# A change to a kernel

A Trainium2 kernel in Tile. Each change is traced through the code before it is run; then its result is given, and at the end why.

## The inputs

From the reference program:

~~~python
D_MODEL = 1024
BATCH = 1
SEQ = 1024
DEPTH = 1
DEC_BATCH = 8
DEC_SEQ = 16
PAST_LEN = 256
CHUNK = 64
HA = 8
DH = 64
H_IDX = 8
D_IDX = 64
TOPK_MAX = 256
Q_BLOCK = 128
NUM_BUCKETS = 32
MAX_DISTANCE = 128
HB = 4
DK = 128
DV = 128
CONV_B = 4
D_FF = 2816
CONV_F = 3
D_PLE = 256
EPS = 1e-6
NEG = -1e30
WA = HA * DH
WB_K = HB * DK
WB_V = HB * DV
C_CONV_B = 2 * WB_K + WB_V
SPLITS = [WA, WA, WA, H_IDX * D_IDX, D_IDX, H_IDX, WB_K, WB_K, WB_V, WB_V, HB, HB, D_MODEL, D_MODEL]
D_IN = sum(SPLITS)
kernel_name = 'hybrid_dsa_gdn_stream'
_drawn_inputs = setup_inputs
def setup_inputs(seed: int = 0) -> dict:
    key = jax.random.key(seed)
    ks = jax.random.split(key, 32)
    nrm = jax.random.normal
    f32 = jnp.float32
    inp = {}
    inp['x_prompt'] = nrm(ks[0], (BATCH, SEQ, D_MODEL), f32)
    inp['x_sample'] = nrm(ks[1], (DEC_BATCH, DEC_SEQ, D_MODEL), f32)
    inp['p_prompt'] = nrm(ks[2], (DEPTH, BATCH, SEQ, D_PLE), f32)
    inp['p_sample'] = nrm(ks[3], (DEPTH, DEC_BATCH, DEC_SEQ, D_PLE), f32)
    inp['cache_k'] = nrm(ks[4], (DEPTH, DEC_BATCH, PAST_LEN, HA, DH), f32)
    inp['cache_v'] = nrm(ks[5], (DEPTH, DEC_BATCH, PAST_LEN, HA, DH), f32)
    inp['cache_kidx'] = nrm(ks[6], (DEPTH, DEC_BATCH, PAST_LEN, D_IDX), f32)
    inp['state_gdn'] = 0.1 * nrm(ks[7], (DEPTH, DEC_BATCH, HB, DK, DV), f32)
    inp['state_gdn_conv'] = nrm(ks[8], (DEPTH, DEC_BATCH, CONV_B - 1, C_CONV_B), f32)
    inp['state_ffn_conv'] = nrm(ks[9], (DEPTH, DEC_BATCH, CONV_F - 1, D_FF), f32)
    inp['norm_mix'] = 1.0 + 0.05 * nrm(ks[10], (DEPTH, D_MODEL), f32)
    inp['w_in'] = nrm(ks[11], (DEPTH, D_MODEL, D_IN), f32) * D_MODEL ** -0.5
    inp['conv_b'] = nrm(ks[12], (DEPTH, CONV_B, C_CONV_B), f32) * CONV_B ** -0.5
    inp['a_log'] = jnp.log(jax.random.uniform(ks[13], (DEPTH, HB), f32, 1.0, 16.0))
    dt = jax.random.uniform(ks[14], (DEPTH, HB), f32, 0.001, 0.1)
    inp['dt_bias'] = jnp.log(jnp.expm1(dt))
    inp['norm_gdn'] = 1.0 + 0.05 * nrm(ks[15], (DEPTH, DV), f32)
    inp['w_proj_a'] = nrm(ks[16], (DEPTH, WA, D_MODEL), f32) * WA ** -0.5
    inp['w_proj_b'] = nrm(ks[17], (DEPTH, WB_V, D_MODEL), f32) * WB_V ** -0.5
    inp['w_out'] = nrm(ks[18], (DEPTH, D_MODEL, D_MODEL), f32) * D_MODEL ** -0.5
    inp['norm_ffn'] = 1.0 + 0.05 * nrm(ks[19], (DEPTH, D_MODEL), f32)
    inp['w_up'] = nrm(ks[20], (DEPTH, D_MODEL, 2 * D_FF), f32) * D_MODEL ** -0.5
    inp['conv_ffn'] = nrm(ks[21], (DEPTH, CONV_F, D_FF), f32) * CONV_F ** -0.5
    inp['w_down'] = nrm(ks[22], (DEPTH, D_FF, D_MODEL), f32) * D_FF ** -0.5
    inp['norm_ple'] = 1.0 + 0.05 * nrm(ks[23], (DEPTH, D_MODEL), f32)
    inp['w_ple'] = nrm(ks[24], (DEPTH, D_PLE, D_MODEL), f32) * D_PLE ** -0.5
    inp['w_ple_gate'] = nrm(ks[25], (DEPTH, D_MODEL, D_MODEL), f32) * D_MODEL ** -0.5
    inp['rel_bias'] = 0.5 * nrm(ks[26], (NUM_BUCKETS, HA), f32)
    inp['norm_final'] = 1.0 + 0.05 * nrm(ks[27], (D_MODEL,), f32)
    return inp
def setup_inputs(seed=0):
    import zlib
    import numpy as np
    out = dict(_drawn_inputs(seed))
    spreads = {}
    factors = {'norm_gdn': 3.545, 'norm_ple': 21.838}
    for name, (base, spread) in spreads.items():
        noise = np.random.default_rng([zlib.crc32(name.encode()), seed]).standard_normal(out[name].shape)
        drawn = base * np.exp(spread * noise) if base else spread * noise
        out[name] = __import__('jax').numpy.asarray(drawn.astype(out[name].dtype))
    for name, factor in factors.items():
        out[name] = (out[name] * factor).astype(out[name].dtype)
    return out
~~~

## The kernel

This version passes the check below. Parts that the changes do not touch are left out, as marked.

~~~python
import math
from contextlib import ExitStack
import concourse.bass as bass
import concourse.tile as tile
from concourse import mybir
F32 = mybir.dt.float32
F32R = mybir.dt.float32r
BF = mybir.dt.bfloat16
I32 = mybir.dt.int32
I16 = mybir.dt.int16
U16 = mybir.dt.uint16
AF = mybir.ActivationFunctionType
OP = mybir.AluOpType
# ... lines 14 to 16 left out
T = 1152
TP = 1024
NB, BW = 3, 384
KD = 8
# ... lines 21 to 27 left out
PE, ACT, DVE, POOL, SP, DMA = "pe", "act", "dve", "pool", "sp", "dma"
# ... lines 29 to 32 left out
class _Event:
    def __init__(self):
        self.t = None
class _Banks:
    def __init__(self, pool, shape, name, n, dt=F32, cols=None):
        self.pool, self.shape, self.name, self.dt, self.cols = pool, shape, name, dt, cols
# ... lines 39 to 49 left out
    def give(self, t, at):
        self.free.append((at, self.held.pop(id(t))[1]))
# ... lines 52 to 64 left out
        self.done = _Event()
class _Driver:
    LAT, MARGIN = 0.2, 0.2
    OWN = {PE: 0.0, ACT: 0.13, DVE: 0.13, POOL: 0.13, SP: 0.0}
    def __init__(self, nc):
        self.nc = nc
        self.clk = {e: 0.0 for e in (PE, ACT, DVE, POOL, SP)}
        self.threads, self.cur, self.bus = [], None, 0.0
        self.port = {DVE: 0.0, POOL: 0.0}
    def spawn(self, gen, prio=5, after=None):
# ... lines 75 to 80 left out
        return th.done
    def set(self, ev):
        ev.t = self.cur.t
    def stored(self, ev):
        ev.t = max(self.cur.t, self.cur.dma)
    def give(self, banks, t):
        banks.give(t, max(self.cur.t, self.cur.dma))
    def note(self, e, cost, port=False, load=False):
# ... lines 89 to 92 left out
        if port:
            s = max(s, self.port[POOL if e == DVE else DVE])
# ... lines 95 to 102 left out
    def _step(self, th, start, value=None):
# ... lines 104 to 108 left out
        except StopIteration:
            th.done.t = th.t
# ... lines 111 to 126 left out
    def run(self, *events):
        while any(e.t is None for e in events):
# ... lines 129 to 137 left out
            elif isinstance(w, _Event) or w == DMA:
# ... lines 139 to 142 left out
class _Queue:
    def __init__(self, drv, eng, name):
        self.drv, self.eng, self.name = drv, eng, name
    def __getattr__(self, op):
        f = getattr(self.eng, op)
        def call(*a, **k):
# ... lines 149 to 151 left out
            elif self.name == SP:
                self.drv.note(SP, self.cost(op, a, k), load=bass.MemoryType.DRAM in str(a[1].space))
            else:
                self.drv.note(self.name, self.cost(op, a, k), self.name == POOL or self.shares(a))
# ... lines 156 to 165 left out
    def shares(self, a):
        x = [x for x in a if hasattr(x, "space") and (x is a[0] or len(x.shape) > 2 or x.shape[-1] > 1)]
        return self.name == DVE and len(x) > 2 and not any(bass.MemoryType.PSUM in str(y.space) for y in x)
    def cost(self, op, a, k):
        n = 1
        for d in a[0].shape[1:]:
            n *= d
        if self.name == PE:
            if op == "transpose":
                return 0.11
            if a[1].dtype == F32:
                m = a[1].shape[-1]
                return max(0.11 if m <= 64 else 0.215, n * 1.68e-3)
            return max(0.058, n * (0.45e-3 if a[1].dtype == F32R else 0.425e-3))
        if self.name == SP:
            row = min(self.row(a[0]), self.row(a[1]))
            size = n * a[0].shape[0]
            return 0.05 + size / row * max(0.0025, row * 4 / 360e3)
        acc = 0.25 if k.get("accum_out") is not None else 0.0
        if self.name == ACT:
            return 0.2 + n * 0.84e-3 + acc
        if self.name == DVE:
# ... lines 188 to 190 left out
            if op == "tensor_reduce":
                n = 1
                for d in a[1].shape[1:]:
# ... lines 194 to 202 left out
class _Engines:
    def __init__(self, drv, nc):
        self.tensor, self.scalar = _Queue(drv, nc.tensor, PE), _Queue(drv, nc.scalar, ACT)
        self.vector, self.gpsimd = _Queue(drv, nc.vector, DVE), _Queue(drv, nc.gpsimd, POOL)
        self.sync = _Queue(drv, nc.sync, SP)
        self.own = _Queue(drv, nc.scalar, SP)
class _Job:
    merge = False
    def __init__(self, src, nk, rhs, evac, m=128, blocks=range(NB), need=None, pre=None, late=False,
                 lag=False, spans=None, head=None, last=True):
# ... lines 213 to 215 left out
        self.need, self.pre, self.w, self.prepared, self.done = need, pre, None, _Event(), _Event()
        self.raw, self.loaded, self.late = None, _Event(), late
        self.lag, self.acc, self.full = lag, {}, {b: _Event() for b in blocks}
        self.spans = spans or [slice(b * BW, b * BW + BW) for b in range(NB)]
        self.head, self.last = head or self, last
        self.twins, self.of = [], None
class _Up:
# ... lines 223 to 233 stand in the diff
        self.ctx, self.tc, self.I, self.O = ctx, tc, I, O
        self.drv = _Driver(tc.nc)
        self.nc = _Engines(self.drv, tc.nc)
    def pool(self, st, name, bufs=1, **k):
        return st.enter_context(self.tc.tile_pool(name=name, bufs=bufs, reuse_waits="tile", **k))
    def rsqrt(self, y, x, pool, tag="", bufs=2):
        nc = self.nc
        p, n = x.shape[0], x.shape[1]
# ... lines 242 to 247 left out
        for _ in range(3):
# ... lines 249 to 254 left out
    def split(self, H, L, x, eng=DVE):
        yield ACT
        self.nc.scalar.copy(H, x)
        yield eng
        (self.nc.vector if eng == DVE else self.nc.gpsimd).tensor_sub(L, x, H.bitcast(F32))
    def pair(self, used, k, c, m, ev):
# ... lines 261 to 263 left out
        return [self.wp.tile([128, 8, 128], F32R, name=n)[:, :k, :m] for n in ("wh", "wl")]
    def part(self, wh, wl, raw, both=False):
        nc = self.nc
        yield ACT
        nc.scalar.copy(wh, raw)
        n = raw.shape[1]
        if both:
            for k in range(0, n, 4):
                kk = slice(k, min(n, k + 4))
                e, q = self.pick(DVE, POOL)
                yield e
                q.tensor_sub(wl[:, kk], raw[:, kk], wh[:, kk].bitcast(F32))
            return
        for k in range(0, n, 2):
            kk = slice(k, min(n, k + 2))
            yield POOL
            nc.gpsimd.tensor_sub(wl[:, kk], raw[:, kk], wh[:, kk].bitcast(F32))
    def weights(self):
        nc = self.nc
        i, used = 0, []
        while True:
# ... lines 285 to 304 left out
            wh, wl = yield from self.pair(used, j.nw, 128, j.m, j.done)
            yield from self.part(wh, wl, j.raw, j.merge or i < 8)
            j.w = wh, wl
            self.drv.set(j.prepared)
    def down_loads(self):
        yield self.ju[20].prepared[B2T4]
        yield self.ju[20].prepared[S4Y]
# ... lines 312 to 320 left out
    def more_raws(self, raws):
        yield self.ju[21].done[B2T4]
# ... lines 323 to 325 left out
    def more_accs(self):
        got, self.dnw = set(), []
        for _ in range(3):
            x = yield self.ups
            got.add(next(i for i in range(3) if self.ups.views[i] is x))
            for old, new, own, n, k in ((self.up1, self.dn1, {1, 2}, 4, {}), (self.up0, self.dn0, {0}, 2, dict(side="right"))):
                if own <= got:
                    old.close()
                    got -= own
# ... lines 335 to 341 left out
        self.drv.cur.dma = t
        yield DMA
        self.drv.set(j.loaded)
    def down_weights(self, j, used):
# ... lines 346 to 348 left out
        else:
            yield used[n - 2] if n < 2 else self.ju[21].done[B2T4]
        self.down.append(j.done)
        if n % 3 == 2:
            t = self.TH[3].rearrange("p a b c -> p (a b c)")
            wh, wl = [t[:, z:z + j.nw * 128].rearrange("p (k m) -> p k m", m=128) for z in (0, 1024)]
        else:
            wh, wl = [self.wp.tile([128, 8, 128], F32R, name=x)[:, :j.nw] for x in ("wh", "wl")]
        yield j.loaded
        yield ACT
        self.nc.scalar.copy(wh, j.raw)
        self.drv.spawn(self.down_rest(j, wh, wl), 1)
    def down_rest(self, j, wh, wl):
        for k in range(0, j.nw, 4):
            yield DVE
            kk = slice(k, min(j.nw, k + 4))
            self.nc.vector.tensor_sub(wl[:, kk], j.raw[:, kk], wh[:, kk].bitcast(F32))
        self.drv.give(j.home, j.whole)
        j.w = wh, wl
        self.drv.set(j.prepared)
    def up_loads(self):
        nc = self.nc
        for j in self.ju:
            if j.f > 1:
                yield self.ju[j.f - 2].prepared[S4Y]
                yield self.ju[j.f - 2].prepared[B2T4]
            if j.f == 1:
                yield self.fev
# ... lines 377 to 384 stand in the diff
    def up_sums(self):
        nc, q = self.nc, {}
        for j in self.ju:
            yield j.loaded
            a1, a2, b1, b2 = j.raw
            for n in (0, 1, 3, 2) if j.f == 0 else range(4):
                i = (S1T1, S2T2, S3T3, S4Y)[n]
                yield self.ju[j.f - 1].prepared[i] if j.f else self.hev2 if n < 2 else self.fev
                if j.f == 0 and n:
                    yield self.split3[0] if n == 1 else self.ju[0].prepared[S2T2]
# ... lines 395 to 401 stand in the diff
                j.parts[i] = o
                self.drv.set(j.summed[i])
    def up_weights(self, j, used):
        if j.f == 0:
            yield self.hev2
            self.drv.spawn(self.up_loads(), 1)
            self.drv.spawn(self.up_sums(), 0)
# ... lines 409 to 411 left out
        j.parts.update(zip((A1X, A2X, B2T4), (j.raw[0], j.raw[1], j.raw[3])))
        for i in up_order(j.f):
            if i in (S2T2, S3T3, S1T1, S4Y):
                yield j.summed[i]
            if self.upn % 2 == 0:
                self.upw = yield from self.pair(used, 8, 128, 128, _Event())
            wh, wl = [w[:, self.upn % 2 * 4:self.upn % 2 * 4 + 4] for w in self.upw]
            if self.upn % 2:
                used[-1] = j.done[i]
            self.upn += 1
            yield ACT
            self.nc.scalar.copy(wh, j.parts[i])
            self.drv.spawn(self.up_rest(j, i, wh, wl), 1 if j.f else 0)
    def up_rest(self, j, i, wh, wl):
        e, q = self.pick(DVE, POOL) if j.f else (DVE, self.nc.vector)
        n = 4 if e == DVE else 2
        for k in range(0, 4, n):
            yield e
            q.tensor_sub(wl[:, k:k + n], j.parts[i][:, k:k + n], wh[:, k:k + n].bitcast(F32))
        j.w[i] = wh, wl
        self.drv.set(j.prepared[i])
# ... lines 433 to 437 left out
    def dense(self, jobs):
        nc, drv = self.nc, self.drv
        ends = []
        for j in jobs:
# ... lines 442 to 450 left out
            for j, b, i, k0, k1 in units:
                cols = j.spans[b]
                if k0 == 0 and j.head is not j:
                    j.acc[b] = j.head.acc[b]
                    if (b, i) == (j.blocks[0], 0):
                        yield j.prepared
                elif k0 == 0:
                    bank = yield (self.acc0 if j.blocks == (0,) and self.acc0.free else self.accs)
                    j.acc[b] = bank[:j.m]
                    if cols.stop - cols.start > BW:
                        j.acc[b] = self.accs.held[id(bank)][2][:, :cols.stop - cols.start]
                    elif cols.stop - cols.start < BW:
                        j.acc[b] = bank[:j.m, :cols.stop - cols.start]
                    full = j.full[b] = j.full.get(b) if i == 0 else _Event()
                    ends.append(drv.spawn(self.evac(j, j.evacs[i], b, cols, bank, full), 0))
                    if (b, i) == (j.blocks[0], 0):
                        yield j.prepared
                wh, wl = j.w
                acc = j.acc[b]
                for k in range(k0, k1):
# ... lines 471 to 474 left out
                    H, L = j.rhs(k, cols)
                    kw = i * j.nk + k
                    yield PE
                    nc.tensor.matmul(acc, wh[:, kw], H, start=k == 0 and j.head is j, stop=False)
                    nc.tensor.matmul(acc, wh[:, kw], L, start=False, stop=False)
                    nc.tensor.matmul(acc, wl[:, kw], H, start=False, stop=k == j.nk - 1 and j.last)
                if k1 == j.nk:
                    if (b, i) == (j.blocks[-1], len(j.evacs) - 1):
                        drv.set(j.done)
                    if j.last:
                        drv.set(j.head.full[b])
        for e in ends:
            yield e
    def up_products(self, j):
        nc, drv = self.nc, self.drv
        bank = {}
        drv.spawn(self.evac_up(j, bank), 0 if j.f else -1)
# ... lines 492 to 500 stand in the diff
                    evs, H, L = self.up_rhs(i, u, k)
# ... lines 502 to 510 stand in the diff
        if i == A1X:
            return self.opev[k], self.B1H[:, k, u], self.B1L[:, k, u]
        if i in (A2X, S4Y):
            z, c = int(i == S4Y), slice(u * 288, u * 288 + 288)
            return self.opev[4 + k], self.B2H[:, k, z, c], self.B2L[:, k, z, c]
        t = {S2T2: 1, S3T3: 2, S1T1: 0, B2T4: 3}[i]
        return self.tev[t][k], self.TH[t][:, k, u], self.TL[t][:, k, u]
    def evac(self, j, evac, b, cols, acc, full):
        if j.pre is not None:
            x = yield from j.pre(b, cols)
            yield full
            yield from evac(b, cols, acc, x)
        else:
            yield full
            yield from evac(b, cols, acc)
    def build(self):
        tc, ctx = self.tc, self.ctx
        ctx.enter_context(tc.manual_schedule())
        self.cp = self.pool(ctx, "cst")
# ... lines 530 to 535 left out
        self.qiT = dp.tile([512, T], F32, name="qiT")
        self.qaT = dp.tile([512, T], F32, name="qaT")
        self.kTs = dp.tile([512, T], F32, name="kTs")
        self.vTs = dp.tile([512, T], F32, name="vTs")
        self.kis = dp.tile([64, T], F32, name="kis")
# ... lines 541 to 544 left out
        self.qkv = dp.tile([12, 128, T], F32, name="qkv")
        self.sgb = dp.tile([4, 128, T], F32, name="sgb")
        self.gates = dp.tile([16, 128, T], F32, name="gates")
        self.oaT = dp.tile([4, 128, T], F32, name="oaT")
        self.obT = dp.tile([4, 128, T], F32, name="obT")
        self.gsc = dp.tile([9, 128, 4, 4, 128], F32, name="gsc")
        self.pbT = dp.tile([8, 128, T], F32, name="pbT")
        self.ppT = dp.tile([8, 128, T], F32, name="ppT")
        self.x2T = dp.tile([8, 128, T], F32, name="x2T")
        self.AT = dp.tile([22, 128, T], F32, name="AT")
        self.mixers()
        self.merge_ffn()
    def constants(self):
        nc, cp = self.nc, self.cp
        c = cp.tile([128, 552], F32, name="c")
        self.ident, self.tri, self.trib, self.onesb = [c[:, i:i + 128] for i in range(0, 512, 128)]
        self.bm, self.hmask = c[:, 512:520], c[:, 520:552]
        self.ones = cp.tile([128, 128], F32, name="ones")
# ... lines 563 to 569 stand in the diff
        self.cst = c
    def mixers(self):
        I, drv = self.I, self.drv
        self.sh = ExitStack()
        hpool = self.sh.enter_context(self.tc.tile_pool(name="h", bufs=1, side="right", reuse_waits="tile"))
        H = hpool.tile([128, KD, T], F32R, name="H")
        L = hpool.tile([128, KD, T], F32R, name="L")
        self.H, self.L = H, L
        rhs = lambda k, cols: (H[:, k, cols], L[:, k, cols])
# ... lines 579 to 584 left out
        self.cvp = conv.enter_context(self.tc.tile_pool(name="cv", bufs=1, side="right", reuse_waits="tile"))
        self.exts = _Banks(self.cvp, [128, 412], "ext", 2)
# ... lines 587 to 590 left out
        first = [None, 4, 5, 8, 9, 10]
        order = [(f, (0,)) for f in first] + [(None, (1, 2))] + [(f, (0, 1)) for f in range(4)]
        rest = [*range(16, 28), 4, 28, 5, 29, 6, 30, 7, 31, *range(8, 16), *range(32, 48)]
        order += [(f, (1, 2) if f in first else (0, 1, 2)) for f in rest]
        need = lambda b, k: self.hready[b][k]
        jobs = []
        for f, blocks in order:
            if f is None:
                j = _Job(I["w_sm"], KD, rhs, self.evac_small, m=80, blocks=blocks, need=need)
            elif f < 4:
                j = _Job(I["w_in"][f], KD, rhs, self.evac_qi(f), blocks=blocks,
                         need=lambda b, k: self.hready[b + 1][k], spans=[slice(256, 704), slice(704, T)])
# ... lines 603 to 609 left out
        with ExitStack() as st:
# ... lines 611 to 615 left out
            self.sm = self.pool(smp, "sm", side="right").tile([80, T], F32, name="sm")
            with ExitStack() as s2:
# ... lines 618 to 621 left out
                drv.run(cst, *n1, *[j.prepared for j in jobs[:12]], *[self.fin[f][0] for f in first])
# ... lines 623 to 632 left out
            with ExitStack() as s2:
# ... lines 634 to 637 left out
                with ExitStack() as s3:
                    drv.run(*self.samples(s3), *ev, self.jb[-1].done)
# ... lines 640 to 652 left out
    def first_loads(self, jobs, p):
        nc, I, drv = self.nc, self.I, self.drv
# ... lines 655 to 665 left out
        first = [(w, 0), (None, None), (x, 0, 0), (x, 0, 1), (x, 0, 2), (x, 0, 3), (w, 1), (x, 1, 0), (x, 1, 1),
# ... lines 667 to 669 left out
        for f, *a in first:
# ... lines 671 to 676 left out
            if f is None:
                if a[0] is None:
                    nc.sync.dma_start(self.nrm, I["norms"])
# ... lines 680 to 685 left out
                ev = self.xev[a[0]][a[1]] if f == x else self.rowev[a[0]][a[1]] if f == rows else jobs[a[0]].loaded
            drv.spawn(self.arrival(ev, drv.cur.dma), 0)
        yield SP
        nc.sync.dma_start(self.cwb, I["conv_b"])
        nc.sync.dma_start(self.cwf, I["conv_ffn"])
        nc.sync.dma_start(self.ngd, I["norm_gdn"])
        yield DMA
# ... lines 693 to 698 stand in the diff
        yield DMA
        drv.set(self.scev)
    def arrival(self, ev, t):
        self.drv.cur.dma = t
        yield DMA
        self.drv.set(ev)
    def first_parts(self):
        nc, cols = self.nc, slice(0, BW)
        yield self.nev
        for k in range(KD):
            yield self.xev[0][k // 2]
            H, g = self.H[:, k, cols], self.nrm[:, 0, k:k + 1]
            yield ACT
            nc.scalar.activation(H, self.xv[0][:, k], AF.Copy, scale=g)
            self.drv.spawn(self.first_rest(k, H, g), 1)
    def first_rest(self, k, H, g):
        yield DVE
        self.nc.vector.scalar_tensor_tensor(self.L[:, k, 0:BW], self.xv[0][:, k], g, H.bitcast(F32),
                                            op0=OP.mult, op1=OP.subtract)
        self.drv.set(self.hready[0][k])
    def norm1_block(self, b, p):
        nc, drv = self.nc, self.drv
# ... lines 721 to 760 left out
        R = pr[:, :BW]
        if b == 0:
            yield ACT
            nc.scalar.copy(self.R1, R)
# ... lines 765 to 771 left out
        for k in range(KD):
            hf = sq[:, k]
            yield DVE
            nc.vector.scalar_tensor_tensor(hf, xb[:, k], self.nrm[:, 0, k:k + 1], R, op0=OP.mult, op1=OP.mult)
# ... lines 776 to 779 left out
    def norm1_parts(self, b, k, hf):
        nc, cols = self.nc, slice(b * BW, b * BW + BW)
        yield ACT
        nc.scalar.copy(self.H[:, k, cols], hf)
        e, q = self.pick(DVE, POOL)
        yield e
        q.tensor_sub(self.L[:, k, cols], hf, self.H[:, k, cols].bitcast(F32))
        self.drv.set(self.hready[b][k])
    def scaled(self, o, acc, b, scale=1.0):
        nc = self.nc
        if b == 0:
            yield self.r1
            yield DVE
            nc.vector.scalar_tensor_tensor(o, acc[:o.shape[0]], scale, self.R1[:o.shape[0]], op0=OP.mult, op1=OP.mult)
        else:
            yield ACT
            nc.scalar.activation(o, acc[:o.shape[0]], AF.Copy, scale=scale)
        self.drv.give(self.acc0 if id(acc) in self.acc0.held else self.accs, acc)
    def evac_qi(self, f):
        nc = self.nc
        dest = self.qiT[f * 128:f * 128 + 128]
        def go(b, cols, acc):
            whole = self.accs.held[id(acc)][2]
            n = 128 if b == 0 else 224
            for a, z in ((0, n), (n, 448)):
                o = yield self.evs
                q = nc.own
# ... lines 807 to 819 left out
    def evac_in(self, f):
        nc, O = self.nc, self.O
        rows = slice((f % 4) * 128, (f % 4) * 128 + 128)
        def go(b, cols, acc):
# ... lines 824 to 833 left out
            elif f >= 32:
# ... lines 835 to 843 left out
            else:
# ... lines 845 to 847 left out
                elif f < 12:
# ... lines 849 to 857 left out
    def evac_conv(self, f):
        nc, O, I = self.nc, self.O, self.I
        h, kind = divmod(f - 16, 4)
        ch = (kind - 1) * 4 + h
        last = self.cvp.tile([128, 2, 3], F32, name="last", bufs=4)
        def go(b, cols, acc):
            w = self.cwb[:, ch]
            ext = yield self.exts
            es = ext[:, 259:411].rearrange("p (b q) -> p b q", q=19)
# ... lines 867 to 931 left out
        nc, I, gp, sm = self.nc, self.I, self.gp, self.sm
# ... lines 933 to 1039 left out
        drv = self.drv
# ... lines 1041 to 1096 left out
        for g, h, t, prod, _, _ in steps:
# ... lines 1098 to 1111 left out
        for g, h, t, prod, pos, _ in steps:
# ... lines 1113 to 1123 left out
        for g, h, t, _, pos, _ in steps:
# ... lines 1125 to 1140 left out
        nc, p, I, SC = self.nc, self.ixp, self.I, self.SC
# ... lines 1142 to 1148 left out
            kb = p.tile([128, 272], F32, name="kb")
# ... lines 1150 to 1190 left out
    def topk_rows(self, s0, s1, ACT_SUM, z):
# ... lines 1192 to 1202 left out
        s, R = slice(0, s1 - s0), range(s1 - s0)
# ... lines 1204 to 1209 left out
        cnt, sg, kk, ka, acc, c2 = [col() for _ in range(6)]
# ... lines 1211 to 1323 left out
        drv = self.drv
# ... lines 1325 to 1404 left out
        nc, p, drv = self.nc, self.gd, self.drv
# ... lines 1406 to 1434 left out
        nc, p, drv = self.nc, self.gd, self.drv
# ... lines 1436 to 1512 left out
        nc, p, drv = self.nc, self.gd, self.drv
# ... lines 1514 to 1545 left out
        nc, drv = self.nc, self.drv
# ... lines 1547 to 1563 left out
        nc, drv, Z, W = self.nc, self.drv, self.Z, self.W
# ... lines 1565 to 1652 left out
        nc, O, p, drv = self.nc, self.O, self.gsp, self.drv
# ... lines 1654 to 1719 left out
        nc, p, drv = self.nc, self.gsp, self.drv
# ... lines 1721 to 1777 left out
        nc, drv = self.nc, self.drv
# ... lines 1779 to 1797 left out
        nc, p, drv = self.nc, self.gsp, self.drv
# ... lines 1799 to 1837 left out
        drv = self.drv
# ... lines 1839 to 1848 left out
        self.used, self.kept = [[[_Event() for _ in range(4)] for _ in range(8)] for _ in range(2)]
# ... lines 1850 to 1856 left out
        drv = self.drv
# ... lines 1858 to 1867 left out
        nc, drv = self.nc, self.drv
# ... lines 1869 to 1894 left out
        nc, p, drv = self.nc, self.atp, self.drv
# ... lines 1896 to 1962 left out
        nc, drv, p = self.nc, self.drv, self.atp
# ... lines 1964 to 1992 left out
    def attn_pair(self, w, h, pr):
        nc, drv = self.nc, self.drv
# ... lines 1995 to 2002 left out
        done = None
        for k in range(pr + 1):
# ... lines 2005 to 2013 left out
            done = drv.spawn(self.attn_step(vv, po, pt, k, n, pr, done), 4)
# ... lines 2015 to 2025 left out
    def attn_step(self, vv, po, pt, k, n, pr, after):
        nc, drv = self.nc, self.drv
# ... lines 2028 to 2037 left out
        for i in range(2):
# ... lines 2039 to 2041 left out
            last = kk >= 2 * pr
# ... lines 2043 to 2068 left out
        nc, I, p, drv = self.nc, self.I, self.asp, self.drv
# ... lines 2070 to 2179 left out
    def merge_jobs(self):
        I, H, L = self.I, self.H, self.L
# ... lines 2182 to 2197 left out
        self.Re = {w: [_Event() for _ in range(NB)] for w in (0, 4)}
# ... lines 2199 to 2202 left out
        self.ju = [_Up(f) for f in range(22)]
        self.uev = [_Event() for _ in range(22)]
# ... lines 2205 to 2209 left out
        self.piece, self.last = _Event(), None
        self.lastsq, self.xready = {z: _Event() for z in self.PIECES}, {(d, z): _Event() for d in range(8) for z in self.PIECES}
        self.summed, self.turned, self.allt, self.scaled2 = [_Event() for _ in range(4)]
        self.rlast = {}
        self.part_done, self.quarter = {}, {}
# ... lines 2215 to 2221 left out
        for b in range(NB):
            for ds in (range(4), range(4, 8)):
                heads = {}
                for k0, k1 in ((0, 8), (8, 16), (16, 22)):
                    if b and ds[0] == 0 and k0 == 8:
                        self.jd += gate(b - 1)
                    for d in ds:
                        j = _Job(I["w_down"][d][:, k0:k1], k1 - k0, up(k0), self.evac_down(d), blocks=(b,),
                                 pre=self.pre_down(d), late=True, head=heads.get(d), last=k1 == 22,
# ... lines 2231 to 2235 left out
                        for f in range(k0, k1):
                            self.part_done[b, f] = j.done
# ... lines 2238 to 2242 left out
        self.add_jobs(self.jpp + self.jb + self.ja + self.jo + self.ju + self.jd)
    def merge_loads(self, prev, last):
        spawn = self.drv.spawn
        def part(n, src, k0, ks, c):
            nc = self.nc
            H, L = [x[:, k0:k0 + 4, c * BW:c * BW + BW] for x in (self.H, self.L)]
            yield SP
            nc.sync.dma_start(L[:, ks].bitcast(F32), src.rearrange("k p t -> p k t")[:, ks, c * BW:c * BW + BW])
            yield DMA
            for k in range(ks.start, ks.stop):
                yield ACT
                nc.scalar.copy(H[:, k], L[:, k].bitcast(F32))
                e, q = self.pick(DVE, POOL)
                yield e
                q.tensor_sub(L[:, k], L[:, k].bitcast(F32), H[:, k].bitcast(F32))
                self.drv.set(self.kev[n][k][c])
        def load_b(c):
            yield last.full[c]
            for k in (0, 2):
                spawn(part("b", self.obT, 0, slice(k, k + 2), c), 2)
        def load_a(cs, more):
            for k in range(4):
                for e in more + [e for h in (2 * k, 2 * k + 1) for e in self.kept[h]]:
                    yield e
                for c in cs:
                    yield last.full[c] if k > 1 else self.jpp[-1].done
                    spawn(part("a", self.oaT, 4, slice(k, k + 1), c), 2)
        def load_p(c, k):
            nc, cols = self.nc, slice(c * BW, c * BW + BW)
            yield last.full[c - 1] if c else prev.done
# ... lines 2273 to 2276 left out
            yield last.full[c]
            yield from self.split(self.H[:, 4 + k, cols], self.L[:, 4 + k, cols], x, (DVE, POOL)[k])
# ... lines 2279 to 2300 left out
        nc, drv = self.nc, self.drv
# ... lines 2302 to 2310 left out
    def evac_pa(self, d):
        nc, drv = self.nc, self.drv
        def go(b, cols, acc, tm):
# ... lines 2314 to 2318 left out
            yield POOL
# ... lines 2320 to 2324 left out
            nc.vector.scalar_tensor_tensor(self.ML[:, d, cols], m, 0.5, self.MH[:, d, cols].bitcast(F32),
                                           op0=OP.mult, op1=OP.subtract)
# ... lines 2327 to 2336 left out
    def sumsq(self, x, d, b, cols, step):
        nc, drv = self.nc, self.drv
# ... lines 2339 to 2342 left out
        else:
# ... lines 2344 to 2347 left out
            yield POOL
            nc.gpsimd.tensor_add(ssq, ssq, s)
            drv.give(self.sqs, s)
    def evac_out(self, d):
        nc, drv = self.nc, self.drv
        c = d % 4
        def lower(b, xx, both):
            g = self.nrm[:, 1, d:d + 1]
            H, L = both(self.B2H), both(self.B2L)
            yield ACT
            nc.scalar.activation(H, xx, AF.Copy, scale=g)
            yield DVE
            nc.vector.scalar_tensor_tensor(L, xx, g, H.bitcast(F32), op0=OP.mult, op1=OP.subtract)
            drv.set(self.opev[d][b])
        def go(b, cols, acc, x):
# ... lines 2363 to 2370 left out
            g = self.nrm[:, 1, d:d + 1]
            part = lambda t: t[:, c].rearrange("p h (b q) -> p h b q", q=96)[:, :, b]
            T1, T3, T4 = [part(self.TR[t]) for t in (0, 2, 3)]
            f = lambda t: t.bitcast(F32)
            lo, hi = [x[:, z:z + 192].rearrange("p (h q) -> p h q", q=96) for z in (0, 192)]
            both = lambda t: t[:, c].rearrange("p z (h b q) -> p z h b q", b=NB, q=96)[:, :, :, b]
            xx = x.rearrange("p (z h q) -> p z h q", z=2, q=96)
            def to(o, i, y, op):
                yield DVE
                nc.vector.scalar_tensor_tensor(o, i, g, y, op0=OP.mult, op1=op)
            if d < 4:
                yield ACT
                nc.scalar.activation(part(self.B1H), lo, AF.Copy, scale=g)
# ... lines 2384 to 2396 stand in the diff
                nc.vector.tensor_sub(part(self.TL[1]), t, f(part(self.TH[1])))
                drv.set(self.tev[1][c][b])
                yield self.opev[d][b]
                yield from to(T4, lo, t, OP.subtract)
                yield from to(T3, hi, T3, OP.subtract)
                drv.give(self.sqs, t2)
            drv.set(self.opev[d][b] if d < 4 else self.tpev[d][b])
# ... lines 2404 to 2409 left out
    def up_states(self):
        s = yield self.sqs
        self.scf = s[:, :352].rearrange("p (f b q) -> p f b q", b=8, q=2)
        yield SP
        self.nc.sync.dma_start(self.scf, self.I["sc_f"])
        yield DMA
        self.drv.set(self.sfev)
        for e in self.uev:
            yield e
        self.drv.give(self.sqs, s)
    def up_parts(self, t):
# ... lines 2421 to 2426 left out
        elif t == 3:
            yield self.split3[2]
        if t:
            self.TL[t] = self.hp.tile([128, 4, 2, 288], F32R, name="T%d" % {2: 0, 3: 2}[t])
        rest = None
        for k in range(4):
# ... lines 2433 to 2436 left out
            R, H, L = self.TR[t][:, k], self.TH[t][:, k], self.TL[t][:, k]
            yield ACT
            nc.scalar.copy(H, R)
            rest = self.drv.spawn(self.up_part(t, k, R, H, L, rest), 1 if t else 0)
        yield rest
        self.drv.set(self.split3[t])
        if t == 3:
            self.cs.views.append(self.hp.tile([128, 4, 2, 288], F32, name="T3")
                                 .rearrange("p a b c -> p (a b c)")[:, :T])
            self.cs.free.append((self.drv.cur.t, 0))
    def up_part(self, t, k, R, H, L, prev):
        if prev is not None:
            yield prev
        yield DVE
        self.nc.vector.tensor_sub(L, R, H.bitcast(F32))
        for b in range(NB):
            self.drv.set(self.tev[t][k][b])
    def evac_up(self, j, bank):
        nc, drv, p, f = self.nc, self.drv, self.fp, j.f
        yield self.fev
# ... lines 2457 to 2522 stand in the diff
        es = ext[:, 1026:].rearrange("p (b q) -> p b q", q=18)
        q16 = lambda x: x.rearrange("p (b q) -> p b q", q=16)
        cw = self.cwf[:, f]
        c = yield self.cs
        for o, src in ((c[:, :512], [ext[:, k:k + 512] for k in range(3)]),
                       (c[:, 512:TP], [ext[:, 512 + k:TP + k] for k in range(3)]),
                       (q16(c[:, TP:]), [es[:, :, k:k + 16] for k in range(3)])):
# ... lines 2530 to 2534 left out
        yield POOL
        nc.gpsimd.tensor_copy(self.cfs[:, f % 11], ext[:, 1008:1170].rearrange("p (b q) -> p b q", q=18)[:, :, 16:18])
# ... lines 2537 to 2539 left out
        drv.give(self.exts, ext)
# ... lines 2541 to 2544 left out
            nc.vector.tensor_mul(v[:, a:a + 576], v[:, a:a + 576], c[:, a:a + 576])
        drv.give(self.cs, c)
        yield SP
        nc.sync.dma_start(self.AT[f], v)
        drv.give(self.vs, v)
        drv.stored(self.ast[f])
# ... lines 2551 to 2560 stand in the diff
            nc.sync.dma_start(a, self.AT[f][:, b * BW:b * BW + BW])
            yield DMA
            yield ACT
            nc.scalar.copy(H, a)
            yield DVE
            nc.vector.tensor_sub(L, a, H.bitcast(F32))
# ... lines 2567 to 2577 left out
    def evac_down(self, d):
        nc, drv = self.nc, self.drv
        def go(b, cols, acc, _):
# ... lines 2581 to 2584 left out
            y, (H, L) = self.X4[b][:, d], self.H3[b]
            yield DVE
            nc.vector.tensor_mul(t, acc, self.R2[:, cols])
# ... lines 2588 to 2592 left out
            g = self.nrm[:, 2, d:d + 1]
            yield ACT
            nc.scalar.activation(H[:, d], y, AF.Copy, scale=g)
            yield DVE
            nc.vector.scalar_tensor_tensor(L[:, d], y, g, H[:, d].bitcast(F32), op0=OP.mult, op1=OP.subtract)
# ... lines 2598 to 2600 left out
            if d == 7:
                drv.spawn(self.rms(b, cols, self.Re[4][b]), 1)
# ... lines 2603 to 2621 left out
    def rms_all(self):
        nc = self.nc
        pt = yield self.rpb
        for b in range(NB):
            yield self.rev[0][7][b]
            if b == NB - 1:
                yield self.ju[0].done[A2X]
# ... lines 2629 to 2638 left out
        for b in range(NB):
# ... lines 2640 to 2645 left out
            nc.scalar.copy(self.R2[:, b * BW:b * BW + BW], pt[:, :BW])
            self.drv.give(self.rpb, pt)
            self.drv.set(self.Re[0][b])
    def rms(self, b, cols, ev):
        if b < NB - 1:
            yield self.quarter[b + 1].done
        pt = yield from self.rms_rows(cols)
        yield ACT
        self.nc.scalar.copy(self.R2[:, cols], pt[:, :BW])
        self.drv.give(self.rpb, pt)
        self.drv.set(ev)
    def evac_pp(self, d):
        nc, drv = self.nc, self.drv
        def go(b, cols, acc):
# ... lines 2660 to 2664 left out
            nc.own.dma_start(self.ppT[d][:, cols], t)
# ... lines 2666 to 2674 left out
    def evac_pg(self, d):
        nc, drv = self.nc, self.drv
        def go(b, cols, acc, t):
            c, n = min(b, NB - 1), cols.stop - cols.start
            x = self.X4[c][:, d, cols.start - c * BW:cols.stop - c * BW]
            if (d, b) == (0, NB - 1):
                self.nlast = self.wp2.tile([128, 8], F32, name="nl", bufs=1)
                yield DVE
                nc.vector.tensor_scalar(self.nlast, self.nrm[:, 3], -2.0 ** -13, None, op0=OP.mult)
# ... lines 2684 to 2686 left out
            yield self.Re[4][c]
# ... lines 2688 to 2690 left out
            nc.vector.tensor_mul(g, acc[:, :n], self.R2[:, cols])
# ... lines 2692 to 2701 left out
            if c == NB - 1:
# ... lines 2703 to 2705 left out
                else:
                    if b < NB:
                        drv.set(self.piece)
                        self.last = yield self.sqs
                    yield ACT
                    nc.scalar.activation(self.last[:, cols.start - c * BW:cols.stop - c * BW], x, AF.Square)
# ... lines 2712 to 2725 left out
        nc, drv, b = self.nc, self.drv, NB - 1
# ... lines 2727 to 2800 left out
    def final(self, b, cols):
        nc, drv = self.nc, self.drv
        y, n = lambda d: self.X4[b][:, d], BW
        R = yield from self.rms_rows(cols)
# ... lines 2805 to 2814 left out
        nc, drv = self.nc, self.drv
# ... lines 2816 to 2828 left out
    def merge_ffn(self):
        drv, tc = self.drv, self.tc
# ... lines 2831 to 2834 left out
        self.R2 = self.rp.tile([128, T], F32, name="R2")
# ... lines 2836 to 2850 left out
        self.B1H, self.B1L = q("B1H"), q("B1L")
# ... lines 2852 to 2854 left out
        self.TH, self.TL = {1: q("T1H")}, {1: q("T1L")}
# ... lines 2856 to 2858 left out
        self.ups = _Views([p.tile([128, 2, 512], F32, name="up0"), None, None])
        self.ups.free = self.ups.free[:1]
# ... lines 2861 to 2866 left out
        for t in (0, 2, 3):
            self.TH[t] = p.tile([128, 4, 2, 288], F32R, name="T%dH" % t)
        self.TL[0] = p.tile([128, 4, 2, 288], F32R, name="T0L")
        with ExitStack() as st:
# ... lines 2871 to 2883 left out
            for i in (1, 2):
                self.ups.views[i] = p.tile([128, 2, 512], F32, name="up%d" % i)
# ... lines 2886 to 2897 left out
            t = self.hp.tile([128, 6, BW], F32, name="T3")
# ... lines 2899 to 2990 left out
def kernel(**inputs):
# ... lines 2992 to 2996 left out
    I = {k: nc.dram_tensor("in_" + k, a.shape, mybir.dt.from_np(a.dtype), kind="ExternalInput").ap()
# ... lines 2998 to 3004 left out
~~~

## The check

Each version is built for the chip and then run in the instruction-level simulator with its race detector on. The run must end, and the outputs must be finite and agree with the reference within bounds. A version can fail by a data race, a semaphore race, a deadlock, NaN or inf, wrong values, a read of memory that it has not written, or a refusal by the build. The simulator fills memory that was never written with NaN and refuses most reads of bytes that still belong to an earlier tile. Tile gives a tile its slot at its first write; tiles of one tag take their slots in the order in which the code first writes them, while other ready work may be reordered; a deadlock over slots is found when the kernel is built.

## Change 1, to the kernel above

~~~diff
--- before.py
+++ after.py
@@ -223,11 +223,12 @@
     src = 0
     def __init__(self, f):
         self.f, self.w = f, [None] * 7
-        self.prepared, self.done, self.full, self.summed = [[_Event() for _ in range(7)] for _ in range(4)]
+        self.prepared, self.done, self.full, self.summed, self.kept = [[_Event() for _ in range(7)] for _ in range(5)]
         self.loaded, self.parts = _Event(), {}
 A1X, A2X, S2T2, S3T3, S1T1, B2T4, S4Y = range(7)
 def up_order(f):
-    return (A1X, S1T1, A2X, S2T2, S4Y, S3T3, B2T4) if f == 0 else range(7)
+    return (A1X, S1T1, A2X, S2T2, S4Y, S3T3, B2T4) if f == 0 else (A1X, S1T1, S2T2, A2X, S3T3, S4Y, B2T4)
+CHAIN = {S2T2: A1X, S3T3: S2T2, B2T4: S3T3, S4Y: S1T1}
 class _Kernel:
     PIECES = {NB - 1: slice((NB - 1) * BW, T - 128), NB: slice(T - 128, T)}
     def __init__(self, ctx, tc, I, O):
@@ -377,8 +378,8 @@
             g, v = [p.tile([128, 8, 128], F32, name=n, bufs=1)
                     for p, n in (((self.fp, "wg"), (self.fp, "wv")) if j.f % 2 else ((self.wp, "wr"), (self.hp, "wr2")))]
             yield SP
-            nc.sync.dma_start(g, self.I["w_up"][j.f])
-            nc.sync.dma_start(v, self.I["w_up"][22 + j.f])
+            nc.sync.dma_start(g, self.I["w_up"][22 + j.f])
+            nc.sync.dma_start(v, self.I["w_up"][j.f])
             yield DMA
             j.raw = g[:, 0:4], g[:, 4:8], v[:, 0:4], v[:, 4:8]
             self.drv.set(j.loaded)
@@ -395,7 +396,7 @@
                 if j.f == 1 and n >= 2:
                     yield self.split3[3]
                 o = q[n] = (self.hp if n < 2 else self.fp).tile([128, 4, 128], F32, name="s%d" % n, bufs=1)
-                x, y = ((b1, b2), (q[0], a1), (a1, b1), (q.get(1), a2))[n]
+                x, y = ((b1, b2), (q[0], a1), (a1, b1), (a2, q.get(1)))[n]
                 e, w = self.pick(DVE, POOL) if j.f else (DVE, nc.vector)
                 yield e
                 (w.tensor_sub if n else w.tensor_add)(o, x, y)
@@ -492,9 +493,14 @@
         for i in up_order(j.f):
             yield j.prepared[i]
             wh, wl = j.w[i]
-            bank[i] = yield self.ups
-            if (j.f, i) == (21, S4Y):
+            if i in CHAIN:
+                bank[i] = bank[CHAIN[i]]
+                yield j.kept[CHAIN[i]]
+            else:
+                bank[i] = yield self.ups
+            if (j.f, i) == (21, S3T3):
                 drv.spawn(self.more_accs(), 1)
+            first, own = i not in CHAIN, i in CHAIN
             for u in range(2):
                 acc = bank[i][:, u, :288]
                 for k in range(4):
@@ -502,9 +508,9 @@
                     for e in evs:
                         yield e
                     yield PE
-                    nc.tensor.matmul(acc, wh[:, k], H, start=k == 0, stop=False)
-                    nc.tensor.matmul(acc, wh[:, k], L, start=False, stop=False)
-                    nc.tensor.matmul(acc, wl[:, k], H, start=False, stop=k == 3)
+                    nc.tensor.matmul(acc, wh[:, k], H, start=first and k == 0, stop=False, skip_group_check=own)
+                    nc.tensor.matmul(acc, wh[:, k], L, start=False, stop=False, skip_group_check=own)
+                    nc.tensor.matmul(acc, wl[:, k], H, start=False, stop=k == 3, skip_group_check=own)
             drv.set(j.done[i])
             drv.set(j.full[i])
     def up_rhs(self, i, u, k):
@@ -563,7 +569,8 @@
         self.nrm = cp.tile([128, 4, 8], F32, name="nrm")
         self.cwb = cp.tile([128, 12, 4], F32, name="cwb")
         self.cwf = cp.tile([128, 22, 3], F32, name="cwf")
-        self.ngd = cp.tile([128, 1], F32, name="ngd")
+        t = cp.tile([128, 5], F32, name="ngd")
+        self.ngd, self.ngf = t[:, 0:1], t[:, 1:5]
         self.cB = cp.tile([128, 8], F32, name="cB")
         yield DVE
         nc.vector.memset(self.ones, 1.0)
@@ -693,6 +700,7 @@
         yield DVE
         nc.vector.tensor_scalar(self.cwb, self.cwb, 0.5, None, op0=OP.mult)
         nc.vector.tensor_scalar(self.ngd, self.ngd, 0.5, None, op0=OP.mult)
+        nc.vector.tensor_scalar(self.ngf, self.nrm[:, 1, 0:4], -1.0, None, op0=OP.mult)
         yield self.fin[4][0]
         yield SP
         nc.sync.dma_start(self.scb, I["sc_b"])
@@ -2384,13 +2392,14 @@
                 yield ACT
                 nc.scalar.activation(T3, hi, AF.Copy, scale=g)
                 yield from to(part(self.B1L), lo, f(part(self.B1H)), OP.subtract)
-                yield from to(T1, lo, T3, OP.subtract)
+                yield DVE
+                nc.vector.scalar_tensor_tensor(T1, lo, self.ngf[:, d:d + 1], T3, op0=OP.mult, op1=OP.add)
             else:
                 yield self.opev[d - 4][b]
                 t2 = yield self.sqs
                 t = t2[:, :192].rearrange("p (h q) -> p h q", q=96)
                 drv.spawn(lower(b, xx, both), 0)
-                yield from to(t, hi, T1, OP.add)
+                yield from to(t, hi, T1, OP.subtract)
                 yield ACT
                 nc.scalar.copy(part(self.TH[1]), t)
                 yield DVE
@@ -2457,66 +2466,47 @@
         u1, u2, u3 = [p.tile([128, 2, 288], F32, name="u%d" % n, bufs=1) for n in range(3)]
         parts = lambda x: x[:, :T].rearrange("p (b z h q) -> p z h b q", b=NB, z=2, q=96)
         own = lambda x: x.rearrange("p h (b q) -> p h b q", q=96)
-        def add(i, o, x, op=OP.add, last=True):
+        y = lambda i: bank[i][:, :, :288]
+        R, v = parts(self.R2), None
+        for i in up_order(f):
+            if i == A2X:
+                v = yield self.vs
+                vx, vy = [parts(v)[:, z] for z in range(2)]
+            if i == S1T1 and f:
+                yield self.uev[f - 1]
+            if i == B2T4:
+                ext = yield self.exts
+                es = ext[:, 1026:].rearrange("p (b q) -> p b q", q=18)
+                g = parts(ext[:, 2:2 + T])
+                yield self.sfev
+                yield POOL
+                nc.gpsimd.memset(ext[:, 0:2], 0.0)
+                nc.gpsimd.tensor_copy(es[:, :, 0:2], self.scf[:, f])
+                for e in self.Re[0]:
+                    yield e
+                x = own(u3)
+                q16 = lambda x: x.rearrange("p (b q) -> p b q", q=16)
+                for o, i_, r in ((g[:, 1, :, :2], x[:, :, :2], R[:, 1, :, :2]),
+                                 (ext[:, 962:1026], x[:, 0, 2, :64], self.R2[:, 960:TP]),
+                                 (es[:, 0:2, 2:], q16(x[:, 0, 2, 64:]), q16(self.R2[:, TP:TP + 32])),
+                                 (es[:, 2:8, 2:], q16(x[:, 1, 2]), q16(self.R2[:, TP + 32:]))):
+                    yield DVE
+                    nc.vector.tensor_mul(o, i_, r)
+                drv.set(self.uev[f])
             yield j.full[i]
-            y = bank[i][:, :, :288]
-            yield DVE
-            if op == OP.add:
-                nc.vector.tensor_add(o, y if len(o.shape) == 3 else own(y), x)
+            if i in (A1X, S1T1, S2T2):
+                yield ACT
+                nc.scalar.copy({A1X: u1, S1T1: u3, S2T2: u2}[i], y(i))
+            elif i == B2T4:
+                yield DVE
+                nc.vector.tensor_mul(g[:, 0], own(y(i)), R[:, 0])
             else:
-                nc.vector.tensor_sub(o, x, y if len(o.shape) == 3 else own(y))
-            if last:
+                o, x = {A2X: (vx, own(u1)), S3T3: (u3, u3), S4Y: (vy, own(u2))}[i]
+                yield DVE
+                nc.vector.tensor_add(o, own(y(i)) if len(o.shape) == 4 else y(i), x)
+            if i in (A2X, S4Y, B2T4):
                 drv.give(self.ups, bank[i])
-        if f == 0:
-            u1, u2 = u2, u1
-        yield j.full[A1X]
-        yield ACT
-        nc.scalar.copy(u1, bank[A1X][:, :, :288])
-        drv.give(self.ups, bank[A1X])
-        ext = yield self.exts
-        es = ext[:, 1026:].rearrange("p (b q) -> p b q", q=18)
-        yield self.sfev
-        yield POOL
-        nc.gpsimd.memset(ext[:, 0:2], 0.0)
-        nc.gpsimd.tensor_copy(es[:, :, 0:2], self.scf[:, f])
-        g, R = parts(ext[:, 2:2 + T]), parts(self.R2)
-        if f == 0:
-            yield from add(A2X, g[:, 0], own(u1))
-            yield from add(S2T2, u2, u1)
-            yield from add(S1T1, u3, u2, OP.subtract)
-            yield from add(S4Y, u1, u3, OP.subtract)
-            v = yield self.vs
-            vx, vy = [parts(v)[:, z] for z in range(2)]
-            yield from add(S3T3, vy, own(u3), last=False)
-            yield from add(S3T3, u2, u2)
-            yield from add(B2T4, vx, own(u2))
-            for e in self.Re[0]:
-                yield e
-            yield DVE
-            nc.vector.tensor_mul(g[:, 0], g[:, 0], R[:, 0])
-            x = own(u1)
-        else:
-            yield from add(A2X, u3, u1)
-            yield self.uev[f - 1]
-            yield from add(S2T2, u2, u1)
-            yield DVE
-            nc.vector.tensor_mul(g[:, 0], own(u3), R[:, 0])
-            yield from add(S3T3, u3, u2)
-            v = yield self.vs
-            vx, vy = [parts(v)[:, z] for z in range(2)]
-            yield from add(S1T1, vy, own(u3), OP.subtract, False)
-            yield from add(S1T1, u2, u2, OP.subtract)
-            yield from add(B2T4, vx, own(u3))
-            yield from add(S4Y, u2, u2, OP.subtract)
-            x = own(u2)
-        q16 = lambda x: x.rearrange("p (b q) -> p b q", q=16)
-        for o, i, r in ((g[:, 1, :, :2], x[:, :, :2], R[:, 1, :, :2]),
-                        (ext[:, 962:1026], x[:, 0, 2, :64], self.R2[:, 960:TP]),
-                        (es[:, 0:2, 2:], q16(x[:, 0, 2, 64:]), q16(self.R2[:, TP:TP + 32])),
-                        (es[:, 2:8, 2:], q16(x[:, 1, 2]), q16(self.R2[:, TP + 32:]))):
-            yield DVE
-            nc.vector.tensor_mul(o, i, r)
-        drv.set(self.uev[f])
+            drv.set(j.kept[i])
         drv.spawn(self.up_inner(j, ext, v), 1)
     def up_inner(self, j, ext, v):
         nc, drv, f = self.nc, self.drv, j.f
@@ -2551,10 +2541,10 @@
     def load_up(self, b, fs):
         nc = self.nc
         for f in fs:
-            yield self.part_done[b - 1, f] if b else self.ju[21].done[(A1X, S2T2, S3T3, S1T1)[f // 6]]
+            yield self.part_done[b - 1, f] if b else self.ju[21].done[(A1X, S1T1, S2T2, S3T3)[f // 6]]
             yield self.ast[f]
             H, L = self.AB[f] = [x.rearrange("p a b c -> p (a b c)")[:, f % 6 * BW:f % 6 * BW + BW]
-                                 for x in ((self.B1H, self.B1L), *[(self.TH[t], self.TL[t]) for t in (1, 2, 0)])[f // 6]]
+                                 for x in ((self.B1H, self.B1L), *[(self.TH[t], self.TL[t]) for t in (0, 1, 2)])[f // 6]]
             raws = self.araws if b else self.xs
             a = yield raws
             yield SP
~~~

### Trace

1. Hunks in order.
- `_Up` gains seven `kept` events. `up_order` changes for f > 0, and `CHAIN` is new.
- `up_loads` swaps which half of `w_up` lands in `g` and `v`.
- `up_sums` flips the sign of sum 3.
- `up_products` lets four products reuse an earlier PSUM bank with `start=False` and `skip_group_check`. `more_accs` is spawned at (21, S3T3).
- `constants` widens tile `ngd` to [128, 5] and names `ngf`; `first_loads` fills `ngf`.
- `evac_out` changes the sign of T1.
- `evac_up` is rewritten over `u1`, `u2`, `u3`, `vs`, `exts`.
- `load_up` reorders its events and TH/TL buffers.

2. Algebra. Write a1, a2 for the halves of the tile `g`, now w_up[22+f] (value), and b1, b2 for `v`, now w_up[f] (gate). X1 is d < 4 and X2 is d >= 4; lo and hi are column halves.
The sums are S1 = b1+b2, S2 = S1-a1, S3 = a1-b1, S4 = a2-S2.
`T1` is lo·(-g) + hi·g = X1hi-X1lo. `to(t, hi, T1, OP.subtract)` gives T2 = X2hi-T1. T4's buffer holds X2lo-T2, and T3 is X2hi-X1hi.
These are the Winograd operands, with T4 negated.

3. Chains. Bank A1X holds a1·X1lo, then +S2T2, then +S3T3, then +b2·(X2lo-T2). The end is b1·X1lo+b2·X2lo, gate lo. Bank S1T1 holds S1T1, then +S4·X2hi. A2X stands alone.
`evac_up` takes u1 = P1, u3 = S1T1 and u2 = P1+S2T2.
- vx = A2X+u1 = value lo.
- u3 = (bank after S3T3)+u3 = P1+S2T2+S3T3+S1T1 = gate hi.
- vy = (S1T1+S4Y)+u2 = value hi.
- B2T4 times R gives `g[:, 0]`, gate lo.
`x = own(u3)` supplies gate hi, as the inner convolution expects. The swap of weights and the swap of outputs agree.

4. Do the two orders define names before use? For f = 0: A1X, S1T1, A2X, S2T2, S4Y, S3T3, B2T4. u2 precedes S4Y, u3 precedes S3T3, and `vx, vy` exist from A2X onward, before the dictionary naming them is built. For f > 0, A2X stands before S3T3 and S4Y. Both hold.

5. PSUM bits. `up0` is [128, 2, 512] fp32, 4 KiB, so u = 0 and u = 1 lie in separate banks. A1X's k = 0 matmul has `start=True` for each u, over columns :288, setting the bits there. Chained products write the same 288 columns with `start=False`, so they add. The Trainium skill's PSUM page says a matmul without first_mm accumulates where the bit is set, and that a synchronised read inside a group is allowed. No other group opens in those banks until the give, so no start clears them midway.

6. Is the mid-chain read ordered against the next write? The next product does `yield j.kept[CHAIN[i]]`, set after the evacuation is issued. This places the read earlier in the code, and Tile then puts the semaphore between ACT or DVE and PE. Had the product been issued first, u1 would have read P1+S2T2; `kept` excludes that.

7. Bank supply. f = 0 takes three banks: A1X, S1T1, A2X. Only view 0 is free at first; views 1 and 2 come in one later loop. Does that stall where the earlier code did not? The old evacuation also began with `yield self.fev` before releasing A1X; views 1 and 2 come from that loop without any give, so likely not. After `fev`, S2T2 needs no bank at all.
For f = 1, A1X takes the bank given by A2X, S1T1 takes S4Y's, and A2X takes B2T4's. Every give depends only on work of the same f, so supply keeps flowing.

8. Tail. At (21, S3T3) all three bank requests have been made; S3T3, S4Y and B2T4 are chained. `more_accs` therefore cannot steal one from products. Taking f = 0's views as 0, 1, 2, f = 21 has A1X = 2, S1T1 = 1, A2X = 0, so view 0 returns first. The loop tests {1, 2} and {0} separately, and `dn0` uses `side="right"`. Its pool placement is left out.

9. Reuse of u1..u3, with `bufs=1`. Could evac f write before evac f-1 has read? A1X of f is issued after B2T4 of f-1, which waits `kept[S3T3]`; A2X's read of u1 lies before that. u3 and u2 of f come after `yield self.uev[f - 1]`, set after S4Y's read of u2 and the four muls from u3. No slot cycle arises.

10. Moved waits. `vs` is now held from A2X, `exts` from B2T4. `up_inner` gives `exts`, then `vs`, without needing the next evacuation. The f = 0 wait on `Re[0]` needs `ju[0].done[A2X]`, reached before. `scf` is read before `uev`, so `up_states` cannot release it early. Where `vs` is first filled is left out.

11. Weights. Pairs consume and finish in the same `up_order`. The load of f waits for S4Y and B2T4 of f-2; B2T4 is now last, and A2X was prepared three products earlier. Sum 3 still reads S2 before `up_sums` moves on to the next f.

12. `load_up`: indices 0..3 wait A1X, S1T1, S2T2, S3T3 and use B1, TH[0], TH[1], TH[2]. `up_rhs` maps S1T1 to 0, S2T2 to 1, S3T3 to 2. The sets match; each holds 2304 = 6·384 columns. `down_weights` waits for B2T4 before TH[3].

13. `ngf`: columns 1:5, written from `nrm[:, 1, 0:4]` after its load is issued, read at d = 0..3. It is a [128, 1] SBUF scalar, legal on DVE. Growth is 16 bytes. Each new DVE op has at most one PSUM input; shapes are p h b q against `own(...)`, or three dims for u3.

14. No fault is found. The riskiest access is the chained accumulation after a mid-group read, closed by `yield j.kept[CHAIN[i]]`. The left-out set-up of `vs` and of the pools leaves some deadlock risk. The forecast is a pass.

Verdict before the run: it passes the check (chance of passing: 83 in 100).

### Result

The version passed the check. It also gave the right result on a Trainium2 chip.

## Why change 1 passed

A near version was refused by the build:

~~~text
ValueError: Not enough space for pool "ff" with 37.71875 kb per partition, max_allocated=0 in MemoryType.SB. There was 37.6875 kb per partition left
  Pool allocated at kernel.py:239
  line 2991, in kernel: with ExitStack() as ctx:
~~~

From that version to this one:

~~~diff
--- before.py
+++ after.py
@@ -397,5 +397,5 @@
                     yield self.split3[3]
                 o = q[n] = (self.hp if n < 2 else self.fp).tile([128, 4, 128], F32, name="s%d" % n, bufs=1)
-                x, y = ((b1, b2), (q[0], a1), (a1, b1), (q.get(1), a2))[n]
+                x, y = ((b1, b2), (q[0], a1), (a1, b1), (a2, q.get(1)))[n]
                 e, w = self.pick(DVE, POOL) if j.f else (DVE, nc.vector)
                 yield e
@@ -570,7 +570,7 @@
         self.cwb = cp.tile([128, 12, 4], F32, name="cwb")
         self.cwf = cp.tile([128, 22, 3], F32, name="cwf")
-        self.ngd = cp.tile([128, 1], F32, name="ngd")
+        t = cp.tile([128, 5], F32, name="ngd")
+        self.ngd, self.ngf = t[:, 0:1], t[:, 1:5]
         self.cB = cp.tile([128, 8], F32, name="cB")
-        self.ngf = cp.tile([128, 4], F32, name="ngf")
         yield DVE
         nc.vector.memset(self.ones, 1.0)
~~~

The place most easily broken is space. In the near version, `self.ngf = cp.tile([128, 4], F32, name="ngf")` was a tile of its own. The build then refused pool "ff", which asks for 37.71875 kb with 37.6875 kb left. The gap is 0.03125 kb, or 32 bytes per partition.

The Tile notes' padding of SBUF tiles to 32 bytes per partition explains that figure. Separate tiles of 4 and 16 bytes cost 32 + 32, while `t = cp.tile([128, 5], F32, name="ngd")` holds 20 bytes and costs 32, as the old 4-byte `ngd` did. Sharing it gives back the missing 32 bytes, so "ff" fits, by this count exactly. The rule comes from the message and that padding.

The arithmetic also holds. The bank begun by A1X ends as b1·X1lo + b2·X2lo, and the `start=False` products add where the bits are set, as the Trainium skill's PSUM page states. `yield j.kept[CHAIN[i]]` puts each mid-chain read before the next product in the code, so it orders them. No run without that line is shown (not run).

The trace in hindsight. The forecast was right. Steps 3, 5 and 6 decided it: the chain algebra, the bits and the `kept` wait recount correctly. Step 13 is false: "Growth is 16 bytes". Padded, `ngd` took 32 bytes before and the five-column tile takes 32 now, so growth is 0; a real growth of 32 would have been refused. The trace never saw that space was this tight, since the pool totals are left out. Step 7's "Every give depends only on work of the same f" is also false: for f > 0 each give comes after `yield self.uev[f - 1]`, from f = 2 on each evacuation takes `vs` and `exts` buffers which `up_inner` of an earlier f hands back, and B2T4 waits for `Re[0]`. The pass shows that these waits close no cycle. Step 8's view order (2, 1, 0 at f = 21) recounts. Steps 8 and 10 left pool placement and the set-up of `vs` to unprinted lines; the pass settles both for the build and the simulator, and the right result on the chip is reported too.

To carry over. When a change adds a small constant tile to a kernel whose SBUF is nearly full, count it at its padded size of 32 bytes per partition and check whether it fits in the padding of a tile already there.
